# A change to a kernel

A Trainium2 kernel in raw Bass. Each change is traced through the code before it is run; then its result is given, and at the end why.

## The inputs

From the reference program:

~~~python
D_MODEL = 1024
BATCH = 1
SEQ = 256
DEPTH = 2
N_MIXERS = 2
N_POOL_LAYERS = (DEPTH + 1) // 2
N_MLA_LAYERS = DEPTH // 2
POOL_WINDOWS = (2, 4, 8, 16)
N_POOL_GROUPS = len(POOL_WINDOWS)
POOL_GROUP = D_MODEL // N_POOL_GROUPS
N_HEADS = D_MODEL // 128
QK_NOPE_DIM = 128
QK_ROPE_DIM = 64
V_HEAD_DIM = 128
Q_LORA_RANK = 3 * D_MODEL // 8
KV_LORA_RANK = D_MODEL // 8
QK_HEAD_DIM = QK_NOPE_DIM + QK_ROPE_DIM
ROPE_THETA = 10000.0
Q_BLOCK = 128
D_FF = ((8 * D_MODEL // 3 + 255) // 256) * 256
RMS_EPS = 1e-6
DEPTH_2 = 1
MEM_LEN = 256
NSA_HEADS = 8
NSA_KV_HEADS = 2
NSA_HEAD_DIM = 64
NSA_REP = NSA_HEADS // NSA_KV_HEADS
CMP_BLOCK = 32
CMP_STRIDE = 16
SEL_BLOCK = 64
N_SELECT = 16
WINDOW = 512
NSA_WIDTH = NSA_HEADS * NSA_HEAD_DIM
KV_WIDTH = NSA_KV_HEADS * NSA_HEAD_DIM
GMLP_WIDTH = 256
GMLP_GROUPS = 4
GMLP_CHUNK = 128
CONV_WIDTH = 256
CONV_TAPS = 31
MIX_WIDTH = NSA_WIDTH + GMLP_WIDTH + CONV_WIDTH
IN_WIDTH = sum(IN_SPLITS)
XATTN_HEADS = 4
D_FF_2 = 2816
def setup_inputs(seed=0):
    out = dict(first_inputs(seed))
    for name, value in second_inputs(seed + 1).items():
        if name != "x":
            out[name + "_2"] = value
    return out
def setup_inputs(seed=0):
    import zlib
    import numpy as np
    out = dict(_drawn_inputs(seed))
    spreads = {}
    factors = {'norm_mix': 2.823,
     'norm_ffn': 2.699,
     'pool_scale': 2.942,
     'mla_q_norm': 8.0,
     'mla_kv_norm': 8.0,
     'mix_norm_g_2': 3.068,
     'gmlp_ln_g_2': 8.0,
     'gmlp_ln_b_2': 8.0,
     'gmlp_bs_2': 8.0,
     'conv_dw_b_2': 3.306,
     'conv_ln_g_2': 5.937,
     'conv_ln_b_2': 7.751,
     'mix_out_g_2': 3.68,
     'xattn_norm_g_2': 8.0,
     'mem_norm_g_2': 8.0,
     'ffn_norm_g_2': 4.936,
     'ffn_dw_b_2': 5.005,
     'final_norm_g_2': 2.894}
    for name, (base, spread) in spreads.items():
        noise = np.random.default_rng([zlib.crc32(name.encode()), seed]).standard_normal(out[name].shape)
        drawn = base * np.exp(spread * noise) if base else spread * noise
        out[name] = __import__('jax').numpy.asarray(drawn.astype(out[name].dtype))
    for name, factor in factors.items():
        out[name] = (out[name] * factor).astype(out[name].dtype)
    return out
~~~

## The kernel

This version passes the check below. Parts that the changes do not touch are left out, as marked.

~~~python
from contextlib import ExitStack
import numpy as np
import concourse.bass as bass
from concourse import mybir
F32 = mybir.dt.float32
F32R = mybir.dt.float32r
I32 = mybir.dt.int32
ACT = mybir.ActivationFunctionType
ALU = mybir.AluOpType
AX = mybir.AxisListType
P = 128
SEQ = 256
NT = SEQ // P
D = 1024
KD = D // P
# ... lines 16 to 26 left out
ROPE = 64
# ... lines 28 to 35 left out
NSA_HEADS = 8
DH = 64
GROUPS = 2
REP = NSA_HEADS // GROUPS
NSA_SCALE = float(DH) ** -0.5
CMP_BLOCK = 32
CMP_STRIDE = 16
NCMP = (SEQ - CMP_BLOCK) // CMP_STRIDE + 1
CMP_KT = CMP_BLOCK * DH // P
GW = 256
GG = 4
CW_ = 256
TAPS = 31
PAD = TAPS - 1
XHEADS = 4
QUERY_BANK = (5, 1, 0, 1)
XHD = D // XHEADS
XSCALE = float(XHD) ** -0.5
# ... lines 54 to 62 stand in the diff
C_QN, C_KVN = 32, 35
C_MIXN, C_MOUT, C_XN, C_MEMN, C_FN2 = 36, 44, 52, 60, 68
C_CDB = 76
C_CDW = 78
C_PE = C_CDW + 2 * TAPS
# ... lines 68 to 72 left out
K_ID = 0
K_MASK = K_ID + P
# ... lines 75 to 82 stand in the diff
    c[:, K_ID:K_ID + P] = np.eye(P, dtype=np.float32)
    causal = np.where(np.arange(P)[None, :] <= np.arange(P)[:, None], 0.0, NEG).astype(np.float32)
# ... lines 85 to 87 left out
    end = np.arange(NCMP) * CMP_STRIDE + CMP_BLOCK - 1
    ok = (end[None, None, :] <= t[:, :, None]).transpose(1, 0, 2).reshape(P, NT * NCMP)
    c[:, K_CB:K_CB + NT * NCMP] = np.where(ok, 0.0, NEG)
    c[:, K_C01:K_C01 + NT * NCMP] = ok
# ... lines 92 to 99 stand in the diff
        for tok in range(SEQ):
            lo = max(0, tok - win + 1)
# ... lines 102 to 173 left out
def build(nc, w, consts, bands, out):
    blocks = weight_blocks(w)
    names = [b[0] for b in blocks]
    at = {name: names.index(name) for name in names}
# ... lines 178 to 188 left out
    with ExitStack() as ctx:
        def sb(name, shape, dt=F32):
            return ctx.enter_context(nc.sbuf_tensor(name, shape, dt))
        def sem(name):
            return ctx.enter_context(nc.semaphore(name))
# ... lines 194 to 199 left out
        mh = sb("mh", [P, KD, SEQ], F32R)
        ml = sb("ml", [P, KD, SEQ], F32R)
# ... lines 202 to 207 left out
        con = sb("con", [P, NCONST])
# ... lines 209 to 224 left out
        def at_(name, shape, dt=F32, off=None):
            if off is not None:
                cursor[0] = off
            n = 4
            for d in shape[1:]:
                n *= d
            t = nc.alloc_sbuf_tensor_at(name, shape, dt, offset=base + cursor[0])
            cursor[0] += (n + 31) // 32 * 32
            assert cursor[0] <= REGION - 32, (name, cursor[0])
            return t
# ... lines 235 to 257 left out
        XN = 9 * D * 4
# ... lines 259 to 273 left out
        qt = at_("qt", [P, REP, SEQ], off=0)
        kvc = at_("kvc", [P, 2, SEQ])
        vsw = at_("vsw", [P, NT, 2 * P])
        x4 = at_("x4", [P, 2, GROUPS, SEQ])
        fl = at_("fl", [P, 2, CMP_KT, GROUPS, NCMP])
        cw1 = at_("cw1", [P, 2, CMP_KT, DH])
# ... lines 280 to 286 stand in the diff
        gate = at_("gate", [P, NT, 24])
        glf = at_("glf", [24, SEQ])
        acc2 = at_("acc2", [P, HALF])
        yn = at_("yn", [P, NT, D], off=XN)
        e1 = at_("e1", [P, HALF])
# ... lines 292 to 302 stand in the diff
        ws = acc2[:, :]
        cm = [cw1[:, 0, :, :].rearrange("p k d -> p (k d)")[:, 240 * i:240 * i + 240] for i in range(4)]
# ... lines 305 to 308 left out
        bank = [ctx.enter_context(nc.psum_tensor(f"bank{i}", [P, HALF], F32)) for i in range(8)]
# ... lines 310 to 325 left out
        sq_done, rstd_done = sem("sq_done"), sem("rstd_done")
# ... lines 327 to 342 left out
        z_out, ksw_zero = sem("z_out"), sem("ksw_zero")
        z_params = sem("z_params")
        z_ws, ws_loaded, ws_cut = sem("z_ws"), sem("ws_loaded"), sem("ws_cut")
# ... lines 346 to 352 stand in the diff
                                                        sem("vn_done"), sem("mix_mm"), sem("gy_done"))
        ycs_t, cvln_done, cv_a, cy_done = sem("ycs_t"), sem("cvln_done"), sem("cv_a"), sem("cy_done")
        sc_mm, cm_e, pc_done, pc_t, pc_out = (sem("sc_mm"), sem("cm_e"), sem("pc_done"), sem("pc_t"),
                                             sem("pc_out"))
        mask_cut, acc_out, y_nsa = sem("mask_cut"), sem("acc_out"), sem("y_nsa")
        o_cmp, comp_in = sem("o_cmp"), sem("comp_in")
        n_mm, n_max, n_exp, n_t, n_out = sem("n_mm"), sem("n_max"), sem("n_exp"), sem("n_t"), sem("n_out")
        o_all, y_sq, y_rs, y_scaled = sem("o_all"), sem("y_sq"), sem("y_rs"), sem("y_scaled")
# ... lines 361 to 364 left out
        dve_order, pool_order = sem("dve_order"), sem("pool_order")
# ... lines 366 to 378 left out
        def _(sp):
            def load(n):
                _, _, parts = blocks[n]
                if n >= 3:
                    sp.wait_ge(hi_done, n - 2)
                    sp.wait_ge(lo_done, n - 2)
                for v, (ks, cs_), src in parts:
                    sp.dma_start(v(raw[n % 3])[:, ks, cs_], src).then_inc(raw_full[n % 3], 32 // len(parts))
            def ffn(layer):
# ... lines 388 to 390 left out
                def load_gu(s, j, n):
                    slot = raw[s][:, :].rearrange("p (k h c) -> p k h c", k=KD, h=2)
                    sp.wait_ge(hi_done, n - 2)
# ... lines 394 to 397 left out
                def load_d(s, j, m):
                    if not isinstance(m, int) or m >= 3:
                        sp.wait_ge(d_lo, m - 2)
                    sp.dma_start(draw[s][:, :], dn[bass.ds(j * P, P), :]).then_inc(d_full[s], 16)
                for j in range(3):
                    load_gu((n0 + j) % 3, j, n0 + j)
                sp.wait_ge(region_free, layer + 1)
# ... lines 405 to 413 left out
            for t in range(NT):
                sp.dma_start(xt[:, t, :], x_dram[:, t, :]).then_inc(x_loaded, 16)
# ... lines 416 to 431 left out
            def load_rows(part, signal):
                for i, r, src in part:
                    sp.dma_start(prow[i][r:r + src.shape[0], :], src).then_inc(signal, 16)
            load_rows(rows[:EARLY_ROWS], rows_loaded)
            sp.dma_start(memt[:, :, :], mem_dram).then_inc(mem_loaded, 16)
            load_rows(rows[EARLY_ROWS:], late_rows_loaded)
            n = 1
            while n < NB:
                if names[n].startswith("ffn"):
# ... lines 441 to 446 stand in the diff
                for c in range(2):
                    cs_ = slice(c * HALF, (c + 1) * HALF)
                    sp.wait_ge(scaled, NT + 2 * t + c + 1)
                    sp.dma_start(out_dram[:, t, cs_], xn[:, t, cs_]).then_inc(stored, 16)
            sp.wait_ge(stored, 16 * 2 * NT)
        @block.scalar
        def _(act):
            junk_writer = [None]
            def junk_for(signal, count, width):
                if junk_writer[0] is not None:
                    act.wait_ge(*junk_writer[0])
                junk_writer[0] = (signal, count)
                return junk[:, 0:width]
# ... lines 460 to 470 left out
            def squares(q, src, ready, first):
                for t in range(NT):
                    for c in range(2):
                        if ready is not None:
                            act.wait_ge(ready, first + 2 * t + c)
                        act.activation(junk_for(sq_done, 4 * q + 2 * t + c + 1, HALF),
                                       src[:, t, c * HALF:(c + 1) * HALF], ACT.Square, scale=ROOT_D,
                                       accum_out=ss[:, q, t, c:c + 1]).then_inc(sq_done, 1)
# ... lines 479 to 485 left out
            def mem_block(i):
                n = at[f"mem{i}"]
                act.wait_ge(block_used, n + 1)
                src = bank[7][:, :].rearrange("p (a s) -> p a s", a=2)
                if i < 4:
                    dst = km[:, 2 * i:2 * i + 2, :]
                else:
                    dst = vm[:, :, (i - 4) * 256:(i - 3) * 256]
                act.activation(dst, src, ACT.Copy).then_inc(mem_out, 1)
            def after(name):
                hi(at[name] + 3)
            def ffn(layer, before):
# ... lines 498 to 502 left out
                def step(j, i, jj):
# ... lines 504 to 510 left out
                    if layer == 2:
                        for half, dst in ((0, cg[s]), (1, cu[s])):
                            c2 = C_DW + 2 * NF2 + half * STEPS
                            cb = C_DW + 3 * NF2 + half * STEPS
                            act.activation(dst[:, :], b[:, half * SEQ:(half + 1) * SEQ], ACT.Identity,
                                           scale=col[:, bass.ds(j + c2, 1)],
# ... lines 517 to 551 left out
            act.dma_start(posi[:, :], w["positions"].rearrange("a (t p) -> p (a t)", p=P),
                          allow_slow_non_contiguous=True).then_inc(pos_loaded, 16)
# ... lines 554 to 588 left out
            for t in range(NT):
                act.activation(junk_for(mla_sq, t + 1, QLR), ds[:, t, 0:QLR], ACT.Square,
                               accum_out=mst[:, 0, 0, t:t + 1]).then_inc(mla_sq, 1)
# ... lines 592 to 596 left out
            for t in range(NT):
                act.activation(junk_for(mla_sq, t + 3, KVR), ds[:, t, QLR:QLR + KVR], ACT.Square,
                               accum_out=mst[:, 0, 1, t:t + 1]).then_inc(mla_sq, 1)
            after("down2")
            for f in range(4):
                act.wait_ge(cq_t, f // 2 + 1)
                act.activation(xh[:, f, :], bank[4 + f // 2][:, (f % 2) * SEQ:(f % 2 + 1) * SEQ], ACT.Copy,
                               scale=col[:, C_QN + f:C_QN + f + 1]).then_inc(cq_hi, 1)
# ... lines 605 to 676 left out
            act.activation(wst[:, :, :].rearrange("p g t -> p (g t)"), bank[0][:, :], ACT.Copy).then_inc(ws_out, 1)
            act.wait_ge(block_used, at["z_ksw"] + 1)
            act.wait_ge(ksw_zero, 1)
            for g in range(GROUPS):
                rows_ = slice(g * DH, (g + 1) * DH)
                ins = act.activation(ksw[rows_, g, :, :].rearrange("p a s -> p (a s)"), bank[6][rows_, :], ACT.Copy)
            ins.then_inc(z_out, 1)
            after("z_ksw")
            def nsa_exp(b, g):
                t, br, j0, n = BATCHES[b]
                keys = (t + 1) * P
                act.wait_ge(n_max, b + 1)
                if b >= 1:
                    act.wait_ge(n_t, 2 * (b - 1) + g + 1)
                for j in range(n):
                    h = g * REP + j0 + j
                    act.activation(s2[g][:, j * keys:(j + 1) * keys], bank[g][:, j * keys:(j + 1) * keys], ACT.Exp,
                                   scale=NSA_SCALE, bias=nst[:, 1, t, br, h:h + 1],
                                   accum_out=nst[:, 2, t, br, h:h + 1]).then_inc(n_exp, 1)
            def nsa_pt(b, g):
                act.wait_ge(n_t, 2 * b + g + 1)
                if b >= 1:
                    act.wait_ge(o_all, 2 * (b - 1) + g + 1)
                act.activation(p2[g], bank[6][:, :], ACT.Copy).then_inc(n_out, 1)
            def gelu_square(i):
                act.wait_ge(block_used, at[("z_v", "z_u")[i]] + 1)
                act.wait_ge(*((hc_done, 1) if i == 0 else (gz_d, 3)))
                act.activation(e1[:, :], bank[3][:, :], ACT.Square).then_inc(gz_a, 1)
            def gelu_tanh(i):
                act.wait_ge(gz_d, 3 * i + 2)
                act.activation(e1[:, :], e2[:, :], ACT.Tanh, scale=GELU_S).then_inc(gz_a, 1)
            nsa_exp(0, 0)
            act.wait_ge(block_used, at["z_vsw"] + 1)
            act.activation(vsw[:, :, :].rearrange("p a s -> p (a s)"), bank[7][:, :], ACT.Copy).then_inc(z_out, 1)
            after("z_vsw")
            nsa_exp(0, 1)
            act.wait_ge(block_used, at["z_gl"] + 1)
            act.activation(glf[:, :], bank[3][0:24, 0:SEQ], ACT.Tanh, scale=0.5).then_inc(gl_a, 1)
# ... lines 715 to 724 stand in the diff
            nsa_pt(0, 1)
            nsa_exp(1, 1)
            gelu_square(0)
            nsa_pt(1, 0)
# ... lines 729 to 733 left out
            act.wait_ge(cmp_mm, 1)
            hs = bank[2][0:DH, 0:60]
            act.activation(hg[:, 0, :], hs, ACT.Square).then_inc(cmp_a, 1)
            act.wait_ge(cmp_d, 2)
            act.activation(hg[:, 1, :], hg[:, 2, :], ACT.Tanh, scale=GELU_S).then_inc(cmp_a, 1)
            nsa_pt(2, 0)
            nsa_exp(3, 0)
            gelu_square(1)
            nsa_pt(2, 1)
            gelu_tanh(1)
# ... lines 744 to 792 stand in the diff
            split_t(7, xh, C_XN, 0)
            after(f"wout{WOUT_ORDER[3]}")
            def x_q(h):
                act.wait_ge(block_used, at[f"xq{h}"] + 1)
                act.activation(qx[:, 2 * h:2 * h + 2, :].rearrange("p a s -> p (a s)"), bank[QUERY_BANK[h]][:, :], ACT.Copy) \
# ... lines 798 to 835 left out
        def _(dve):
# ... lines 837 to 977 left out
            def after(name):
                lo(at[name] + 3)
# ... lines 980 to 1078 left out
            for i in range(2, 4):
                if i == 2:
                    dve.wait_ge(v_mm, 3)
                else:
                    dve.wait_ge(block_used, at["ukv"] + 1)
# ... lines 1084 to 1117 left out
            residual(2, block_used, at["wo3"] + 1)
            dve.sem_inc(region_free, 1)
            norm(4, 4, C_FFN + 8)
            after("wo3")
            ffn(1, "mem3")
# ... lines 1123 to 1130 stand in the diff
            split_t(5, xh, xl, C_MIXN, 0)
            after("mem5")
            times_rstd()
            after("z_a")
            dve.wait_ge(z_out, 1)
# ... lines 1136 to 1139 left out
            def conv(first, last):
                for k, c in VECTOR_TAPS[first:last]:
                    tap = col[:, C_CDW + 2 * k + c:C_CDW + 2 * k + c + 1]
                    if k == 0:
                        ins = dve.tensor_scalar(yc[:, 0, :], hc[:, 0, 0:SEQ], tap, col[:, C_CDB:C_CDB + 1],
                                                ALU.mult, ALU.add)
                    else:
                        if (k - 1, c) in VECTOR_TAPS:
                            dve.wait_ge(cv_tap, VECTOR_TAPS.index((k - 1, c)) + 1)
                        else:
                            dve.wait_ge(cv_tap_pool, k)
                        ins = dve.scalar_tensor_tensor(out=yc[:, c, :], in0=hc[:, c, k:k + SEQ], scalar=tap,
                                                       in1=yc[:, c, :], op0=ALU.mult, op1=ALU.add)
                    ins.then_inc(cv_tap, 1)
            def nsa_max(b):
                t, br, j0, n = BATCHES[b]
                dve.wait_ge(n_mm, b + 1)
                for g in range(GROUPS):
                    a = g * REP + j0
                    ins = dve.tensor_reduce(nst[:, 0, t, br, a:a + n], bank[g][:, :].rearrange("p (j s) -> p j s", j=n),
                                            AX.X, ALU.max)
                then(ins)
                top, bias = [nst[:, i, t, br, :].rearrange("p (g j) -> p g j", g=GROUPS)[:, :, j0:j0 + n] for i in (0, 1)]
                dve.tensor_scalar(bias, top, -NSA_SCALE, None, ALU.mult).then_inc(n_max, 1)
            def gelu_in(i):
                dve.wait_ge(gz_a, 2 * i + 1)
                dve.tensor_scalar(e3[:, :], e1[:, :], GELU_C, 1.0, ALU.mult, ALU.add).then_inc(gz_d, 1)
                dve.wait_ge(gz_d, 3 * i + 1)
                dve.tensor_tensor(e2[:, :], e3[:, :], bank[3][:, :], ALU.mult).then_inc(gz_d, 1)
            def gelu_out(i):
                dve.wait_ge(gz_a, 2 * i + 2)
                dve.scalar_tensor_tensor(out=(vg, uu)[i], in0=e1[:, :].rearrange("p (t c) -> p t c", t=NT), scalar=1.0,
                                         in1=bank[3][:, :].rearrange("p (t c) -> p t c", t=NT), op0=ALU.add,
                                         op1=ALU.mult).then_inc(gz_d, 1)
                dve.wait_ge(gz_d, 3 * i + 3)
            gv = gate[:, :, :].rearrange("p t (h b) -> p t b h", b=3)
            def acc_evict(t, br):
                dve.wait_ge(o_all, (2, 4, 8, 12)[2 * t + br])
                r = nst[:, 3, t, br, :]
                then(dve.reciprocal(r, nst[:, 2, t, br, :]))
                then(dve.tensor_tensor(r, r, gv[:, t, 1 + br, :], ALU.mult))
                r = r.rearrange("p (h d) -> p h d", d=1).to_broadcast([P, NSA_HEADS, DH])
                dst = (yn[:, t, 0:HALF], acc2[:, :])[br]
                dve.tensor_tensor(dst.rearrange("p (h d) -> p h d", d=DH),
                                  bank[4 + br][:, :].rearrange("p (h d) -> p h d", d=DH), r, ALU.mult) \
                   .then_inc(acc_out, 1)
                if br == 1:
                    dve.wait_ge(acc_out, 2 * t + 2)
                    return dve.tensor_tensor(yn[:, t, 0:HALF], yn[:, t, 0:HALF], acc2[:, :], ALU.add)
            def comp_add(t):
                dve.wait_ge(o_cmp, t + 1)
# ... lines 1191 to 1197 left out
            conv(12, 18)
            after("z_ksw")
            nsa_max(0)
            conv(18, 24)
# ... lines 1202 to 1212 stand in the diff
                              [list(x4[:, a, :, :].ap[0]), [2, CMP_KT], [SEQ, GROUPS], [CMP_STRIDE, NCMP]])
                pe_ = col[:, C_PE + a * CMP_KT:C_PE + (a + 1) * CMP_KT]
                pe_ = bass.AP(pe_.tensor, pe_.offset, [list(pe_.ap[0]), [1, CMP_KT], [0, GROUPS], [0, NCMP]])
# ... lines 1216 to 1222 stand in the diff
            for t in range(NT):
                dve.bn_stats(lst[:, 6 * t:6 * t + 6], vg[:, t, :])
            then(dve.memset(lst[:, 60:61], 0.0))
            for t in range(NT):
# ... lines 1227 to 1241 stand in the diff
            for t in range(NT):
                then(dve.tensor_scalar(vg[:, t, :], vg[:, t, :], lst[:, 12 + 2 * t:13 + 2 * t], lst[:, 20 + t:21 + t],
                                       ALU.subtract, ALU.mult))
            then(dve.tensor_tensor(vg, vg, lng[:, 0, 0:1, :].to_broadcast([P, NT, GW]), ALU.mult))
            dve.tensor_tensor(vg, vg, lng[:, 0, 1:2, :].to_broadcast([P, NT, GW]), ALU.add).then_inc(vn_done, 1)
            then(acc_evict(0, 1))
# ... lines 1248 to 1255 stand in the diff
                return ap.rearrange("p (t h n) -> p t h n", t=NT, h=NSA_HEADS)
            def m2(ap):
                return ap.rearrange("p (a n) -> p a n", n=NCMP)
            def over_heads(c0):
                return con[:, c0:c0 + NT * NCMP].rearrange("p (t a n) -> p t a n", t=NT, a=1) \
# ... lines 1261 to 1279 stand in the diff
            then(dve.tensor_scalar(mx, mx, TINY, None, ALU.max))
            then(dve.reciprocal(mx, mx))
# ... lines 1282 to 1296 stand in the diff
            for t in range(NT):
                then(dve.tensor_scalar(e3[:, t * GW:(t + 1) * GW], bank[3][:, t * GW:(t + 1) * GW],
                                       lst[:, 40 + 2 * t:41 + 2 * t], lst[:, 44 + t:45 + t], ALU.subtract,
                                       ALU.mult))
            then(dve.tensor_tensor(e3v, e3v, lng[:, 1, 0:1, :].to_broadcast([P, NT, GW]), ALU.mult))
            dve.tensor_tensor(e2v, e3v, lng[:, 1, 1:2, :].to_broadcast([P, NT, GW]), ALU.add) \
               .then_inc(cvln_done, 1)
# ... lines 1304 to 1309 stand in the diff
            dve.sem_inc(y_nsa, 1)
            dve.wait_ge(y_rs, 1)
            for t in range(NT):
# ... lines 1313 to 1319 stand in the diff
            for t in range(NT):
                dve.wait_ge(y_rs, 2 + t)
# ... lines 1322 to 1327 stand in the diff
            normalise(7)
            split_t(7, xh, xl, C_XN, 0)
# ... lines 1330 to 1368 left out
        def _(pool):
# ... lines 1370 to 1409 left out
            inverse_rms(5)
            inverse_rms_after_norm()
# ... lines 1412 to 1418 stand in the diff
                .then_inc(ws_loaded, 16)
            pool.wait_ge(ws_loaded, 16)
            w3 = ws.rearrange("p (g s) -> p g s", g=GG)
            pool.affine_select(out=w3, in_=w3, compare_op=ALU.is_ge, fill=0.0, base=0,
                               pattern=[[0, GG], [-1, P]], channel_multiplier=1).then_inc(ws_cut, 1)
            def conv(k0, k1):
                for k in range(k0, k1):
                    tap = col[:, C_CDW + 2 * k + 1:C_CDW + 2 * k + 2]
                    if k == 0:
                        ins = pool.tensor_scalar(yc[:, 1, :], hc[:, 1, 0:SEQ], tap, col[:, C_CDB + 1:C_CDB + 2],
                                                 ALU.mult, ALU.add)
                    else:
                        pool.wait_ge(cv_tap_pool, k)
                        pool.tensor_scalar(tapped[:, :], hc[:, 1, k:k + SEQ], tap, None, ALU.mult) \
                            .then_inc(tapped_done, 1)
                        pool.wait_ge(tapped_done, k)
                        ins = pool.tensor_tensor(yc[:, 1, :], yc[:, 1, :], tapped[:, :], ALU.add)
                    ins.then_inc(cv_tap_pool, 1)
            def layer_norm_rstd(i, src, dst):
                pool.wait_ge(vn_done, 2 if i == 0 else 5)
# ... lines 1439 to 1447 left out
            pool.wait_ge(y_sq, 4)
            then(pool.tensor_scalar(lst[:, 56:60], lst[:, 34:38], 1.0 / 256, 4.0 * EPS, ALU.mult, ALU.add))
            pool.tensor_tensor(lst[:, 50:54], lst[:, 56:60], mhalf[:, 0:4], ALU.pow).then_inc(y_rs, 1)
            for t in range(NT):
                pool.wait_ge(y_sq, 5 + t)
# ... lines 1453 to 1463 left out
        def _(pe):
# ... lines 1465 to 1516 left out
            def mem_block(i, between=None):
                if i > 0:
                    pe.wait_ge(mem_out, i)
                if i < 4:
                    columns(f"mem{i}", 7, mh, ml, between)
                else:
                    tokens(f"mem{i}", 7, 2 * P, mh, ml)
# ... lines 1524 to 1539 left out
            def ffn(layer, e):
# ... lines 1541 to 1543 left out
                def first_up():
                    pe.wait_ge(lo_done, n0 + 1)
                    for of_lo in (False, True):
                        for k in range(KD):
                            pe.wait_ge(t_lo if of_lo else t_hi, KD * e + k + 1)
                            for half in range(2):
                                o = bank[4 + half][:, of_lo * SEQ:(of_lo + 1) * SEQ]
                                a = (2 * k + half) * P
                                for w_ in ((wh,) if of_lo else (wh, wl)):
                                    ins = pe.matmul(o, w_[n0 % 3][:, a:a + P], (xl if of_lo else xh)[:, k, :],
                                                    start=not of_lo and k == 0 and w_ is wh, stop=True,
                                                    skip_group_check=True)
# ... lines 1556 to 1577 left out
                def down_part(jj, t, c, first, last):
                    s = (m0 + jj) % 3
                    return three(bank[2 * t + c][:, :], hh[s][:, t * P:(t + 1) * P], hl[s][:, t * P:(t + 1) * P],
                                 dh[s][:, c * HALF:(c + 1) * HALF], dl[s][:, c * HALF:(c + 1) * HALF],
                                 first, last, skip_group_check=True)
# ... lines 1583 to 1628 left out
            for k in range(KD):
# ... lines 1630 to 1636 left out
                ins = pe.matmul(b[:, o + P:o + P + EDGE], xt[:, 0, ks], bandr[:, e0:e0 + EDGE], start=False, stop=True,
                                skip_group_check=True)
# ... lines 1639 to 1808 left out
            def tokens_half(name, b, t, a_hi, a_lo):
                h_, l_ = weights(name, KD, 2 * P)
                for k in range(KD):
                    ins = three(bank[b][:, t * 2 * P:(t + 1) * 2 * P], a_hi[:, k, t * P:(t + 1) * P],
                                a_lo[:, k, t * P:(t + 1) * P], h_[:, k, :], l_[:, k, :], k == 0, k == KD - 1)
                if t == 1:
                    ins.then_inc(block_used, 1)
# ... lines 1816 to 1835 left out
            def nsa_pv(b, g):
# ... lines 1837 to 1840 left out
                for j in range(n):
                    h = g * REP + j0 + j
                    for kt in range(t + 1):
                        i = j * (t + 1) + kt
                        c = br * P + g * DH
                        ins = pe.matmul(bank[4 + br][:, h * DH:(h + 1) * DH], p2[g][:, i * P:(i + 1) * P],
                                        vsw[:, kt, c:c + DH], start=(g, j0 + j, kt) == (0, 0, 0), stop=kt == t,
                                        skip_group_check=True)
# ... lines 1849 to 1883 left out
            pe.wait_ge(z_out, 6)
# ... lines 1885 to 1890 left out
            pe.wait_ge(z_ws, 48)
# ... lines 1892 to 1895 left out
            ins.then_inc(cmp_mm, 1)
            nsa_turn(1, 1)
            nsa_pv(1, 0)
            pe.wait_ge(gz_d, 3)
# ... lines 1900 to 1903 left out
            tokens_half("z_u", 3, 1, xh, xl)
# ... lines 1905 to 1950 stand in the diff
            for t in range(NT):
                pe.transpose(bank[2][0:120, t * P:(t + 1) * P], cm[3][:, t * 120:(t + 1) * 120], ident).then_inc(pc_t, 1)
# ... lines 1953 to 1972 stand in the diff
            pe.wait_ge(y_scaled, 6)
            turn(yn, 4, range(4))
# ... lines 1975 to 2062 left out
~~~

## The check

Each version is built for the chip and then run in the instruction-level simulator with its race detector on. The run must end, and the outputs must be finite and agree with the reference within bounds. A version can fail by a data race, a semaphore race, a deadlock, NaN or inf, wrong values, a read of memory that it has not written, or a refusal by the build. The simulator fills memory that was never written with NaN and refuses most reads of bytes that still belong to an earlier tile. The race detector takes semaphore waits and drains, with what follows from them, as order. Queue order serves between TensorE's matmuls and transposes, except in the row-tile case below; on another engine it does not order a compute instruction's write after an earlier compute instruction's read, whatever the distance. It also counts as data races, when nothing orders them, two engines on one PSUM bank and 32-partition quadrant, reads included; two matmuls from different row tiles of one tiling mode into one bank and quadrant; and two Pool instructions in which different Q7 cores both read or both write the same 16 partitions, the cores being counted from each operand's start partition. A wait on an engine's compute instruction covers its earlier compute instructions. Most reads of SBUF or PSUM bytes last written under another tensor's name are refused, padding included.

## Change 1, to the kernel above

~~~diff
--- before.py
+++ after.py
@@ -54,9 +54,8 @@
 GELU_C = 0.044715
 GELU_S = float(np.sqrt(2.0 / np.pi))
 WOUT_ORDER = (2, 3, 0, 1)
-POOL_TAPS = 25
-VECTOR_TAPS = ([(k, 0) for k in range(POOL_TAPS)]
-               + [(k, c) for k in range(POOL_TAPS, TAPS) for c in range(2)])
+POOL_TAPS = 18
+VECTOR_TAPS = [(k, 0) for k in range(TAPS)] + [(k, 1) for k in range(POOL_TAPS, TAPS)]
 BATCHES = ((0, 0, 0, 4), (0, 1, 0, 4), (1, 0, 0, 2), (1, 0, 2, 2), (1, 1, 0, 2), (1, 1, 2, 2))
 HEADS_DONE = [sum(GROUPS * x[3] for x in BATCHES[:b]) for b in range(len(BATCHES) + 1)]
 C_MIX0, C_MIX1, C_FFN = 0, 8, 16
@@ -75,8 +74,8 @@
 K_CB = K_MASK + 3 * P
 K_C01 = K_CB + NT * NCMP
 K_INV = K_C01 + NT * NCMP
-K_SEL = K_INV + ROPE // 2
-NCONST = K_SEL + GW
+K_BLK = K_INV + ROPE // 2
+NCONST = K_BLK + NSA_HEADS
 NPOOL = NG * P + NG * EDGE + NG * P
 def constants():
     c = np.zeros((P, NCONST), np.float32)
@@ -92,8 +91,8 @@
     theta = np.float32(10000.0)
     power = np.arange(0, ROPE, 2, dtype=np.float32) / np.float32(ROPE)
     c[:, K_INV:K_INV + ROPE // 2] = (np.float32(1.0) / (theta ** power).astype(np.float32))[None, :]
-    for g in range(GG):
-        c[g, K_SEL + g * GW // GG:K_SEL + (g + 1) * GW // GG] = 1.0
+    for h in range(NSA_HEADS):
+        c[h * NCMP:(h + 1) * NCMP, K_BLK + h] = 0.5
     bands = np.zeros((P, NPOOL), np.float32)
     full = np.zeros((NG, SEQ, SEQ), np.float64)
     for g, win in enumerate(POOL_WINDOWS):
@@ -280,7 +279,7 @@
         cw2 = at_("cw2", [DH, 2, DH])
         hg = at_("hg", [DH, 4, 2 * GROUPS * NCMP])
         kcm = at_("kcm", [P, GROUPS, NCMP])
-        vcs = at_("vcs", [NCMP, GROUPS, DH])
+        hvr = at_("hvr", [DH, NSA_HEADS * NCMP])
         vbd = at_("vbd", [P, NSA_HEADS * DH])
         hc = at_("hc", [P, 2, PAD + SEQ])
         yc = at_("yc", [P, 2, SEQ])
@@ -292,11 +291,11 @@
         e2 = at_("e2", [P, HALF])
         e3 = at_("e3", [P, HALF])
         wst = at_("wst", [P, GG, P])
-        bsr = at_("bsr", [GG, P])
+        bsc = at_("bsc", [P, GG])
         lng = at_("lng", [P, 2, 2, GW])
         p2 = [gain[:, g * HALF:(g + 1) * HALF] for g in range(GROUPS)]
         nst = at_("nst", [P, 4, NT, 2, NSA_HEADS])
-        lst = at_("lst", [P, 64])
+        lst = at_("lst", [P, 80])
         x4_flat = x4[:, :, :, :].rearrange("p a g s -> p (a g s)")
         vg, uu = [x4_flat[:, i * HALF:(i + 1) * HALF].rearrange("p (t c) -> p t c", t=NT) for i in range(2)]
         pct = kvc[:, 0, :]
@@ -346,7 +345,7 @@
         hc_done, cv_tap, cv_tap_pool = sem("hc_done"), sem("cv_tap"), sem("cv_tap_pool")
         shifted, fl_done, cmp_mm, cmp_a, cmp_d, cmp_out = (sem("shifted"), sem("fl_done"), sem("cmp_mm"),
                                                          sem("cmp_a"), sem("cmp_d"), sem("cmp_out"))
-        vbd_zero, vbd_set = sem("vbd_zero"), sem("vbd_set")
+        kcm_zero, vbd_set = sem("kcm_zero"), sem("vbd_set")
         gl_a, gl_t, gl_done = sem("gl_a"), sem("gl_t"), sem("gl_done")
         gz_a, gz_d = sem("gz_a"), sem("gz_d")
         ws_t, ws_out, ln_rs, vn_done, mix_mm, gy_done = (sem("ws_t"), sem("ws_out"), sem("ln_rs"),
@@ -441,6 +440,12 @@
                     ffn(int(names[n][3:]))
                     n += STEPS
                 else:
+                    if n == at["z_kcvc"] + 6:
+                        sp.wait_ge(z_out, 6)
+                        for g in range(GROUPS):
+                            rows_ = slice(g * DH, (g + 1) * DH)
+                            sp.dma_start(x4[0:DH, :, g, :], kvc[rows_, :, :]).then_inc(shifted, 16)
+                            sp.dma_start(x4[DH:P, :, g, 0:SEQ - 1], kvc[rows_, :, 1:SEQ]).then_inc(shifted, 16)
                     load(n)
                     n += 1
             for t in range(NT):
@@ -715,10 +720,6 @@
             after("z_gl")
             act.wait_ge(block_used, at["z_kcvc"] + 1)
             act.activation(kvc[:, :, :].rearrange("p a s -> p (a s)"), bank[2][:, :], ACT.Copy).then_inc(z_out, 1)
-            act.wait_ge(z_out, 6)
-            for g in range(GROUPS):
-                act.dma_start(x4[0:DH, :, g, :], kvc[g * DH:(g + 1) * DH, :, :]).then_inc(shifted, 16)
-                act.dma_start(x4[DH:P, :, g, 0:SEQ - 1], kvc[g * DH:(g + 1) * DH, :, 1:SEQ]).then_inc(shifted, 16)
             nsa_pt(0, 0)
             nsa_exp(1, 0)
             after("z_kcvc")
@@ -744,49 +745,45 @@
             nsa_exp(3, 1)
             after("z_u")
             act.wait_ge(cmp_mm, 2)
-            act.wait_ge(vbd_zero, 1)
+            act.wait_ge(kcm_zero, 1)
             for g in range(GROUPS):
                 rows_ = slice(g * DH, (g + 1) * DH)
                 ins = act.activation(kcm[rows_, g, :], bank[2][rows_, 64:64 + NCMP], ACT.Copy, scale=0.5)
             ins.then_inc(cmp_out, 1)
-            act.activation(vcs[:, :, :], bank[2][0:NCMP, 128:256].rearrange("n (g d) -> n g d", g=GROUPS), ACT.Copy,
-                           scale=0.5).then_inc(cmp_out, 1)
-            act.wait_ge(cmp_out, 2)
-            for h in range(NSA_HEADS):
-                act.dma_start(vbd[h * NCMP:(h + 1) * NCMP, h * DH:(h + 1) * DH], vcs[:, h // REP, :]) \
-                   .then_inc(vbd_set, 16)
+            def y_squares(s, a, b):
+                for t in range(NT):
+                    act.activation(junk_for(y_sq, 2 * s + t - 1, b - a), yn[:, t, a:b], ACT.Square,
+                                   accum_out=lst[:, 32 + 2 * s + t:33 + 2 * s + t]).then_inc(y_sq, 1)
             nsa_pt(3, 0)
             nsa_exp(4, 0)
+            nsa_pt(3, 1)
+            nsa_exp(4, 1)
             act.wait_ge(cm_e, 1)
             act.activation(cm[1], cm[0], ACT.Exp, scale=NSA_SCALE).then_inc(cm_e, 1)
-            nsa_pt(3, 1)
-            nsa_exp(4, 1)
             nsa_pt(4, 0)
+            nsa_exp(5, 0)
+            act.wait_ge(gy_done, GG)
+            y_squares(1, 512, 768)
             mem_block(6)
-            after("mem6")
-            nsa_exp(5, 0)
             nsa_pt(4, 1)
             nsa_exp(5, 1)
             act.wait_ge(pc_t, NT)
             act.activation(pct[0:120, :], bank[2][0:120, 0:SEQ], ACT.Copy).then_inc(pc_out, 1)
             act.wait_ge(cvln_done, 1)
             act.activation(e1[:, :], e2[:, :], ACT.Tanh, scale=0.5).then_inc(cv_a, 1)
+            after("mem6")
             nsa_pt(5, 0)
-            act.wait_ge(gy_done, 2)
             act.wait_ge(cy_done, 1)
-            for s, (a, b) in ((1, (512, 768)), (2, (768, 1024))):
-                for t in range(NT):
-                    act.activation(junk_for(y_sq, 2 * s + t - 1, b - a), yn[:, t, a:b], ACT.Square,
-                                   accum_out=lst[:, 32 + 2 * s + t:33 + 2 * s + t]).then_inc(y_sq, 1)
-            mem_block(7)
-            after("mem7")
+            y_squares(2, 768, 1024)
             nsa_pt(5, 1)
             split_t(6, xh, C_MOUT, 0, range(4, KD))
+            mem_block(7)
             for t in range(NT):
                 act.wait_ge(y_nsa, t + 1)
                 act.activation(junk_for(y_sq, 5 + t, HALF), yn[:, t, 0:HALF], ACT.Square,
                                accum_out=lst[:, 32 + t:33 + t]).then_inc(y_sq, 1)
             split_t(6, xh, C_MOUT, 4, range(4), 4)
+            after("mem7")
             for i in WOUT_ORDER[:3]:
                 after(f"wout{i}")
             squares(7, xt, res_done, 17)
@@ -1123,8 +1120,7 @@
             residual(3, down_done, 3 + 2 * STEPS)
             dve.wait_ge(gain_loaded, 16)
             times_gain()
-            dve.memset(kcm[:, :, :], 0.0)
-            dve.memset(vbd[:, :], 0.0).then_inc(vbd_zero, 1)
+            dve.memset(kcm[:, :, :], 0.0).then_inc(kcm_zero, 1)
             dve.memset(hc[:, :, 0:PAD], 0.0)
             normalise(6)
             after("mem4")
@@ -1202,11 +1198,12 @@
             after("z_vsw")
             conv(24, 26)
             after("z_gl")
-            nsa_max(1)
             dve.wait_ge(gl_t, 1)
             dve.tensor_scalar(gate[:, :, :], bank[3][:, SEQ:SEQ + NT * 24].rearrange("p (t c) -> p t c", t=NT), 1.0, 0.5,
                               ALU.add, ALU.mult).then_inc(gl_done, 1)
             dve.wait_ge(gl_done, 1)
+            nsa_max(1)
+            conv(26, 30)
             dve.wait_ge(shifted, 64)
             for a in range(2):
                 src = bass.AP(x4[:, a, :, :].tensor, x4[:, a, :, :].offset,
@@ -1216,7 +1213,7 @@
                 dve.tensor_tensor(fl[:, a, :, :, :], src, pe_, ALU.add).then_inc(fl_done, 1)
             dve.wait_ge(fl_done, 2)
             after("z_kcvc")
-            conv(26, 29)
+            conv(30, 31)
             gelu_in(0)
             nsa_max(2)
             gelu_out(0)
@@ -1227,15 +1224,23 @@
                 dve.bn_aggr(lst[:, 12 + 2 * t:14 + 2 * t], lst[:, 6 * t:6 * t + 6]).then_inc(vn_done, 1)
             acc_evict(0, 0)
             after("z_v")
-            conv(29, 33)
+            conv(31, 36)
             dve.wait_ge(cmp_a, 1)
             hs = bank[2][0:DH, 0:60]
             dve.tensor_scalar(hg[:, 3, :], hg[:, 0, :], GELU_C, 1.0, ALU.mult, ALU.add).then_inc(cmp_d, 1)
             dve.wait_ge(cmp_d, 1)
             dve.tensor_tensor(hg[:, 2, :], hg[:, 3, :], hs, ALU.mult).then_inc(cmp_d, 1)
             dve.wait_ge(cmp_a, 2)
-            dve.scalar_tensor_tensor(out=hg[:, 3, :], in0=hg[:, 1, :], scalar=1.0, in1=hs, op0=ALU.add,
-                                     op1=ALU.mult).then_inc(cmp_d, 1)
+            half = GROUPS * NCMP
+            dve.scalar_tensor_tensor(out=hg[:, 3, 0:half], in0=hg[:, 1, 0:half], scalar=1.0, in1=hs[:, 0:half],
+                                     op0=ALU.add, op1=ALU.mult).then_inc(cmp_d, 1)
+            def per_head(ap):
+                return ap.rearrange("p (a n) -> p a n", a=1).to_broadcast([DH, REP, NCMP])
+            for g in range(GROUPS):
+                c = half + g * NCMP
+                dve.scalar_tensor_tensor(out=hvr[:, g * REP * NCMP:(g + 1) * REP * NCMP]
+                                         .rearrange("p (a n) -> p a n", a=REP), in0=per_head(hg[:, 1, c:c + NCMP]),
+                                         scalar=1.0, in1=per_head(hs[:, c:c + NCMP]), op0=ALU.add, op1=ALU.mult)                    .then_inc(cmp_d, 1)
             nsa_max(3)
             dve.wait_ge(ln_rs, 1)
             dve.wait_ge(z_params, 64)
@@ -1248,8 +1253,23 @@
             gelu_in(1)
             gelu_out(1)
             after("z_u")
-            conv(33, len(VECTOR_TAPS))
+            conv(36, len(VECTOR_TAPS))
+            dve.wait_ge(cmp_mm, 2)
+            dve.wait_ge(cmp_out, 1)
+            dve.tensor_tensor(vbd[0:120, :].rearrange("p (h d) -> p h d", d=DH),
+                              bank[2][0:120, SEQ:SEQ + DH].rearrange("p (h d) -> p h d", h=1)
+                              .to_broadcast([120, NSA_HEADS, DH]),
+                              con[0:120, K_BLK:K_BLK + NSA_HEADS].rearrange("p (h d) -> p h d", d=1)
+                              .to_broadcast([120, NSA_HEADS, DH]), ALU.mult).then_inc(vbd_set, 1)
             nsa_max(4)
+            dve.wait_ge(mix_mm, 1)
+            dve.wait_ge(z_ws, 48)
+            for g in range(GG):
+                c = g * GW // GG
+                dve.scalar_tensor_tensor(out=yn[:, :, 512 + c:512 + c + GW // GG],
+                                         in0=bank[3][:, :].rearrange("p (t c) -> p t c", t=NT)[:, :, c:c + GW // GG],
+                                         scalar=bsc[:, g:g + 1], in1=uu[:, :, c:c + GW // GG], op0=ALU.add,
+                                         op1=ALU.mult).then_inc(gy_done, 1)
             n240 = NT * NSA_HEADS * NCMP
             dve.wait_ge(sc_mm, 1)
             def m3(ap):
@@ -1261,19 +1281,15 @@
                     .to_broadcast([P, NT, NSA_HEADS, NCMP])
             def per_row(ap):
                 return ap.rearrange("p (a b) -> p a b", b=1).to_broadcast([P, NT * NSA_HEADS, NCMP])
-            mx = lst[:, 24:24 + 16]
+            mx = lst[:, 64:80]
             for g in range(GROUPS):
                 bias = con[:, K_CB:K_CB + NT * NCMP].rearrange("p (t a n) -> p t a n", t=NT, a=1) \
                     .to_broadcast([P, NT, REP, NCMP])
-                c = g * n240 // GROUPS
-                sc_g = bank[2][:, c:c + n240 // GROUPS].rearrange("p (t h n) -> p t h n", t=NT, h=REP)
+                sc_g = bank[2][:, 0:n240].rearrange("p (t h g n) -> p t h g n", t=NT, h=REP, g=GROUPS)[:, :, :, g, :]
                 then(dve.tensor_tensor(m3(cm[2])[:, :, g * REP:(g + 1) * REP, :], sc_g, bias, ALU.add))
             then(dve.tensor_reduce(mx, m2(cm[2]), AX.X, ALU.max))
             dve.tensor_tensor(m2(cm[0]), m2(cm[2]), per_row(mx), ALU.subtract).then_inc(cm_e, 1)
-            dve.wait_ge(mix_mm, 1)
-            for t in range(NT):
-                dve.tensor_tensor(yn[:, t, 512:768], bank[3][:, t * GW:(t + 1) * GW], uu[:, t, :],
-                                  ALU.mult).then_inc(gy_done, 1)
+            nsa_max(5)
             dve.wait_ge(cm_e, 2)
             then(dve.tensor_tensor(m3(cm[2]), m3(cm[1]), over_heads(K_C01), ALU.mult))
             then(dve.tensor_reduce(mx, m2(cm[2]), AX.X, ALU.add))
@@ -1282,15 +1298,13 @@
             then(dve.tensor_tensor(mx.rearrange("p (t h) -> p t h", t=NT), mx.rearrange("p (t h) -> p t h", t=NT),
                                    gv[:, :, 0, :], ALU.mult))
             dve.tensor_tensor(m2(cm[3]), m2(cm[2]), per_row(mx), ALU.mult).then_inc(pc_done, 1)
-            nsa_max(5)
-            acc_evict(1, 0)
             dve.wait_ge(ycs_t, 1)
             for t in range(NT):
                 dve.bn_stats(lst[:, 6 * t:6 * t + 6], bank[3][:, t * CW_:(t + 1) * CW_])
             then(dve.memset(lst[:, 60:61], 0.0))
             for t in range(NT):
                 dve.bn_aggr(lst[:, 40 + 2 * t:42 + 2 * t], lst[:, 6 * t:6 * t + 6]).then_inc(vn_done, 1)
-            after("mem6")
+            acc_evict(1, 0)
             dve.wait_ge(ln_rs, 2)
             e3v = e3[:, :].rearrange("p (t c) -> p t c", t=NT)
             e2v = e2[:, :].rearrange("p (t c) -> p t c", t=NT)
@@ -1304,6 +1318,7 @@
             dve.wait_ge(cv_a, 1)
             dve.scalar_tensor_tensor(out=yn[:, :, 768:1024], in0=e1[:, :].rearrange("p (t c) -> p t c", t=NT),
                                      scalar=1.0, in1=e2v, op0=ALU.add, op1=ALU.mult).then_inc(cy_done, 1)
+            after("mem6")
             for t in range(NT):
                 ins = comp_add(t)
                 ins.then_inc(comp_in, 1)
@@ -1313,7 +1328,6 @@
                 for i, a, b in ((1, 512, 768), (2, 768, 1024)):
                     dve.tensor_scalar(yn[:, t, a:b], yn[:, t, a:b], lst[:, 48 + 2 * i + t:49 + 2 * i + t], None,
                                       ALU.mult).then_inc(y_scaled, 1)
-            after("mem7")
             dve.wait_ge(comp_in, NT)
             acc_evict(1, 1).then_inc(y_nsa, 1)
             split_t(6, xh, xl, C_MOUT, 0, range(4, KD))
@@ -1322,6 +1336,7 @@
                 dve.tensor_scalar(yn[:, t, 0:HALF], yn[:, t, 0:HALF], lst[:, 48 + t:49 + t], None, ALU.mult) \
                    .then_inc(y_scaled, 1)
             split_t(6, xh, xl, C_MOUT, 4, range(4), 4)
+            after("mem7")
             for i in WOUT_ORDER[:2]:
                 after(f"wout{i}")
             residual(4, block_used, at[f"wout{WOUT_ORDER[3]}"] + 1)
@@ -1412,7 +1427,7 @@
             pool.wait_ge(down_done, 3 + 2 * STEPS)
             pool.dma_start(cw1[:, :, :, :], w["cmp_w1_2"][0].rearrange("a (k p) d -> p a k d", p=P)).then_inc(z_ws, 16)
             pool.dma_start(cw2[:, :, :], w["cmp_w2_2"][0].rearrange("a p d -> p a d")).then_inc(z_ws, 16)
-            pool.dma_start(bsr[:, :], w["gmlp_bs_2"][0]).then_inc(z_ws, 16)
+            pool.dma_start(bsc[:, :], w["gmlp_bs_2"][0].rearrange("g t -> t g"),allow_slow_non_contiguous=True).then_inc(z_ws, 16)
             for i, name in enumerate(("gmlp_ln_g_2", "gmlp_ln_b_2", "conv_ln_g_2", "conv_ln_b_2")):
                 pool.dma_start(lng[:, i // 2, i % 2, :], w[name][0:1, :].to_broadcast([P, GW])).then_inc(z_params, 16)
             pool.dma_start(ws.rearrange("p (g s) -> p g s", g=GG), w["gmlp_ws_2"][0].rearrange("g t s -> t g s")) \
@@ -1905,46 +1920,42 @@
             nsa_turn(2, 1)
             nsa_pv(2, 0)
             tokens_half("mem6", 7, 0, mh, ml)
-            pe.wait_ge(cmp_d, 3)
+            pe.wait_ge(cmp_d, 5)
             for g in range(GROUPS):
                 pe.matmul(bank[2][g * DH:(g + 1) * DH, 64:64 + NCMP], cw2[:, 0, :], hg[:, 3, g * NCMP:(g + 1) * NCMP],
                           start=True, stop=True)
-            for g in range(GROUPS):
-                ins = pe.matmul(bank[2][0:NCMP, 128 + g * DH:128 + (g + 1) * DH],
-                                hg[:, 3, 30 + g * NCMP:30 + (g + 1) * NCMP], cw2[:, 1, :], start=True, stop=True)
+            ins = pe.matmul(bank[2][0:120, SEQ:SEQ + DH], hvr[:, :], cw2[:, 1, :], start=True, stop=True)
             ins.then_inc(cmp_mm, 1)
             nsa_pv(2, 1)
             nsa_scores(4)
             nsa_turn(3, 0)
-            pe.wait_ge(cmp_out, 2)
-            for g in range(GROUPS):
-                for t, j in ((t, j) for t in range(NT) for j in range(REP)):
-                    c = ((g * NT + t) * REP + j) * NCMP
-                    ins = pe.matmul(bank[2][:, c:c + NCMP], qt[:, j, t * P:(t + 1) * P], kcm[:, g, :], start=True, stop=True)
-            ins.then_inc(sc_mm, 1)
+            pe.wait_ge(vn_done, 3)
+            pe.wait_ge(gz_d, 6)
+            for g in range(GG):
+                c = g * GW // GG
+                ins = pe.matmul(bank[3][:, :].rearrange("p (t c) -> p t c", t=NT)[:, :, c:c + GW // GG], wst[:, g, :],
+                                vg[:, :, c:c + GW // GG], start=True, stop=True, skip_group_check=True)
+            ins.then_inc(mix_mm, 1)
             nsa_turn(3, 1)
             nsa_pv(3, 0)
-            pe.wait_ge(vn_done, 3)
-            pe.wait_ge(gz_d, 6)
-            for t in range(NT):
-                pe.matmul(bank[3][:, t * GW:(t + 1) * GW], bsr[:, :], con[0:GG, K_SEL:K_SEL + GW], start=True, stop=False,
-                          skip_group_check=True)
-                for g in range(GG):
-                    o = t * GW + g * GW // GG
-                    ins = pe.matmul(bank[3][:, o:o + GW // GG], wst[:, g, :], vg[:, t, g * GW // GG:(g + 1) * GW // GG], start=False,
-                                    stop=g == GG - 1, skip_group_check=True)
-            ins.then_inc(mix_mm, 1)
+            pe.wait_ge(cmp_out, 1)
+            pe.wait_ge(vbd_set, 1)
+            for t, j in ((t, j) for t in range(NT) for j in range(REP)):
+                c = (t * REP + j) * GROUPS * NCMP
+                ins = pe.matmul(bank[2][:, c:c + GROUPS * NCMP], qt[:, j, t * P:(t + 1) * P],
+                                kcm[:, :, :].rearrange("p g n -> p (g n)"), start=True, stop=True)
+            ins.then_inc(sc_mm, 1)
             nsa_pv(3, 1)
             nsa_scores(5)
             nsa_turn(4, 0)
-            tokens_half("mem6", 7, 1, mh, ml)
-            pe.wait_ge(gy_done, 2)
+            pe.wait_ge(gy_done, GG)
             pe.wait_ge(cv_tap, len(VECTOR_TAPS))
             for t in range(NT):
                 for c in range(2):
                     ins = pe.transpose(bank[3][:, t * CW_ + c * P:t * CW_ + (c + 1) * P],
                                        yc[:, c, t * P:(t + 1) * P], ident)
             ins.then_inc(ycs_t, 1)
+            tokens_half("mem6", 7, 1, mh, ml)
             nsa_turn(4, 1)
             nsa_pv(4, 0)
             pe.wait_ge(pc_done, 1)
@@ -1953,20 +1964,21 @@
             pe.wait_ge(mem_out, 7)
             tokens_half("mem7", 7, 0, mh, ml)
             nsa_pv(4, 1)
+            def nsa_comp(t):
+                pe.matmul(bank[2 + t][:, :], pct[0:120, t * P:(t + 1) * P], vbd[0:120, :], start=True, stop=True) \
+                  .then_inc(o_cmp, 1)
             nsa_turn(5, 0)
-            tokens_half("mem7", 7, 1, mh, ml)
+            pe.wait_ge(pc_out, 1)
+            nsa_comp(0)
             nsa_turn(5, 1)
             nsa_pv(5, 0)
-            pe.wait_ge(pc_out, 1)
             pe.wait_ge(cvln_done, 1)
-            pe.wait_ge(vbd_set, 16 * NSA_HEADS)
-            for t in range(NT):
-                pe.matmul(bank[2 + t][:, :], pct[0:120, t * P:(t + 1) * P], vbd[0:120, :], start=True, stop=True) \
-                  .then_inc(o_cmp, 1)
+            nsa_comp(1)
             nsa_pv(5, 1)
             pe.wait_ge(comp_in, NT)
             pe.wait_ge(y_scaled, 4)
             turn(yn, 0, range(4, KD))
+            tokens_half("mem7", 7, 1, mh, ml)
             pe.wait_ge(t_lo, KD * 6 + 4)
             row_block("wout2", 2, xh, xl, True, False, (1,), False)
             row_block("wout3", 3, xh, xl, False, False, (1,), False)
~~~

### Trace

1. Hunks in order.
- `POOL_TAPS` 25 to 18; `VECTOR_TAPS` is all of column 0, then (18..30, 1).
- `K_SEL` becomes `K_BLK`, 8 columns of 0.5 blocks.
- `vcs` becomes `hvr`; `bsr` becomes `bsc`; `lst` grows to 80.
- `vbd_zero` becomes `kcm_zero`.
- The four `x4` DMAs move from act to SP, before `load(z_kcvc+6)`.
- Act: the `vbd` DMAs go; `y_squares` is split; exp, transpose copies, `mem_block` and `after` calls are reordered.
- DVE: only `kcm` is cleared; the gate precedes `nsa_max(1)`; conv ranges, `hvr`, `vbd`, `gy`, the score view, `mx` and the mem hooks change.
- Pool: transposed `bsc` load.
- PE: `hvr` matmul, merged scores, mix without the bias matmul, `nsa_comp` split, mem halves moved.

2. Taps. `VECTOR_TAPS` has 31+13 = 44 entries. Trip (1,0) waits cv_tap 1, (15,0) waits 15, (30,0) waits 30. Index 31 is (18,1): (17,1) is absent, so it waits `cv_tap_pool` 18, which Pool reaches after k=0..17. (19,1) waits 32 and (30,1) waits 43. The ranges 12-18-24-26-30-31-36-44 leave no gap. Pool's conv calls are left out. In the passing version, index 26 = (25,1) stood before the first `vn_done`, so all Pool taps had to precede `layer_norm_rstd(0)`. With the same structure, 18 arrives in time.

3. Can SP hang at the moved DMAs? Before them SP has passed `load(kcvc+5)`, needing hi_done and lo_done of kcvc+3. These are completed by `after("z_gl")` on act and DVE. Act runs that before the `kvc` copy raising z_out to 6; DVE runs it before waiting `shifted`. The DMAs then give 4*16 = 64. No cycle. The copies of `kvc` are ordered by z_out 6, and DVE's `shifted` wait precedes every `vg` write over `x4`.

4. Does the gate before `nsa_max(1)` hang? It delays n_max 2 until gl_t. Act's `nsa_exp(1, 0)` follows the `kvc` copy. A cycle would need PE to wait on batch 1's exponentials before the gate transpose. Those PE lines are left out, so this stays a small risk.

5. `hvr`. `cmp_d` reaches 1, 2, 3 (key half), 4, 5. `c = half + g*NCMP` gives 30 and 45, the value columns. Each write fills g*60..g*60+59, so all 120 columns are written. Each op has one PSUM operand. Overwriting `hg[:, 3]` after its read is safe: act's Tanh waited cmp_d 2 and DVE waits cmp_a 2. PE waits 5, and M=120, K=64, N=64 fits one bank.

6. `vbd`. The matmul puts value row (h,n) at partition h*15+n, columns 256..319. DVE multiplies by `K_BLK`, 0.5 only in block h, writing all [0:120, 512]. The memset is unnecessary because PE reads only `vbd[0:120, :]`. Act also reads bank 2 for `kcm`; DVE waits `cmp_out` 1, issued by the last of those copies, so the reads do not collide. PE touches bank 2 again only after `vbd_set` 1.

7. Scores. `kcm` is zero outside its diagonal blocks through `kcm_zero`. One K=128 product per (t,j) writes 30 columns: c=0, 120 at t=1 j=0, and 210 last, ending at 240. Columns are (t h g n), matching DVE's view. Old columns 0:60 were read before cmp_d 5, 64:79 before cmp_out, and 256:320 before vbd_set.

8. Mix. PE waits vn_done 3 and gz_d 6, so `vg` is final and bank 3's GELU reads are over. Four matmuls write [P,2,64] each with start=True. The Trainium skill's PSUM page says that start clears bits across the bank and not data; nothing accumulates, so earlier groups survive. DVE computes (mix + `bsc[:, g]`) * `uu`, the same bias now per partition token. `bsc` is [128,4] from a [4,128] source, and DVE waits z_ws 48, all three loads. gy_done reaches 4, which act and PE await. PE's transposes into bank 3 therefore follow those reads.

9. `lst`. Early `y_squares(1)` writes columns 34 and 35, which the old `mx` 24:40 would have overlapped. The new `mx` is 64:80, within 80. Counts: s=1 gives y_sq 1, 2; s=2 gives 3, 4; the last halves 5, 6. The `junk_for` numbers agree. Pool's wait for 4 covers columns 34..37.

10. Cross-engine walk. DVE's `vbd` step needs cmp_mm 2, which PE issues after cmp_d 5; act's `kcm` copy needs the same. PE then runs scores(4), turn(3,0) and mix. Act's pt(3,0) and exp(4,0) need n_max 5, given after `vbd`. PE's turn(3,1) and pv(3,0) need n_out 7, then sc_mm is issued. Act's pt(3,1) and exp(4,1) stand before its cm_e 1 wait, so PE's scores(5) is not held by that wait. DVE issues gy, cm_e 1 and `nsa_max(5)`, whose scores need no cm_e.

11. Continuation. Act's exp gives cm_e 2, then pt(4,0), exp(5,0), gy_done 4 and `mem_block(6)`. PE's second mem6 half follows gy_done and cv_tap 44, both independent of act's mem copy. turn(4,1) needs n_out of (4,0), issued by act before `mem_block(6)`. mem7 waits mem_out 7, which follows. DVE's `acc_evict(1, 0)` needs o_all 8, from pv(3,1). Act's Tanh needs cvln_done, and DVE's cy_done needs cv_a; neither waits on mem7.

12. Tail. `nsa_comp(0)` waits pc_out, so act has read bank 2; `nsa_comp(1)` waits cvln_done, so bank 3 is free. pv(5,1) needs act's pt(5,1), after `y_squares(2)` and cy_done. DVE then gives comp_in 2 and y_scaled 4. PE transposes and finishes mem7; act's `mem_block(7)` after its split finds it. DVE's y_nsa increments do not need mem7. `after("mem7")` prepares wout0, while wout2 and wout3 are ready through the hooks of z_u and mem6. No cycle.

13. Space. `hvr` is 480 bytes against 512, `bsc` 32 against 512, `lst` 64 more: less in total, and `yn` keeps its fixed offset. New tensors are written before being read: `hvr` by DVE, `bsc` by DMA after down_done.

14. No printed line gives a fault. The riskiest access is DVE's read of bank 2 for `vbd` beside act's `kcm` copy, closed by `dve.wait_ge(cmp_out, 1)`. Remaining doubt lies in the omitted Pool conv calls and the gate's PE order. The forecast is a pass.

Verdict before the run: it passes the check (chance of passing: 82 in 100).

### Result

The version passed the check. It also gave the right result on a Trainium2 chip.

## Why change 1 passed

A near version failed with a data race:

~~~text
RaceCondition: Single-core race (core 0)
WRITE(lst_134) without proper synchronization with prior op WRITE(lst_134) which is Activation instruction #417, but this WRITE is only synchronized with Activation instructions through #413.
Prior Instruction I-1447 : ACT Activation wait:S[sq_done]>=28 out=[dt.float32@junk_set:[[512, 128], [1, 256]], dt.float32@lst_134_set+34:[[64, 128], [1, 1]]] in=[dt.float32@yn_126_set+512:[[2048, 128], [1, 256]], 0, 1, 0] func=ActivationFunctionType.Square  update:S[y_sq]++1
[cut]
~~~

From that version to this one:

~~~diff
--- before.py
+++ after.py
@@ -296,5 +296,5 @@
         p2 = [gain[:, g * HALF:(g + 1) * HALF] for g in range(GROUPS)]
         nst = at_("nst", [P, 4, NT, 2, NSA_HEADS])
-        lst = at_("lst", [P, 64])
+        lst = at_("lst", [P, 80])
         x4_flat = x4[:, :, :, :].rearrange("p a g s -> p (a g s)")
         vg, uu = [x4_flat[:, i * HALF:(i + 1) * HALF].rearrange("p (t c) -> p t c", t=NT) for i in range(2)]
@@ -1282,5 +1282,5 @@
             def per_row(ap):
                 return ap.rearrange("p (a b) -> p a b", b=1).to_broadcast([P, NT * NSA_HEADS, NCMP])
-            mx = lst[:, 24:24 + 16]
+            mx = lst[:, 64:80]
             for g in range(GROUPS):
                 bias = con[:, K_CB:K_CB + NT * NCMP].rearrange("p (t a n) -> p t a n", t=NT, a=1) \
~~~

Act's early `y_squares(1, 512, 768)` makes `lst` live at columns 34 and 35 while DVE is still working on the compressed softmax. Its only waits are `act.wait_ge(gy_done, GG)` and the `junk_for` one. DVE reuses `mx` after `dve.wait_ge(cm_e, 2)` and waits for no `y_sq` there. What keeps them apart is `mx = lst[:, 64:80]`, with `lst = at_("lst", [P, 80])` giving it room.

The near version kept `lst[:, 24:24 + 16]`, columns 24 to 39. Its message names the activation that writes `lst` + 34 with `S[y_sq]++1`. Counting act's instructions back from #417: `nsa_exp(5, 0)` gives two (416, 415), `nsa_pt(4, 0)` one (414), so #413 is the `cm[1]` Exp that raises `cm_e` to 2. The later write is therefore likely DVE's second `tensor_reduce(mx, ...)` with ALU.add. The first reduction is ordered before #417, since act waits `cm_e` 1.

Before the change, act's squares waited `cy_done`, which DVE raises after its last use of `mx`; that protected the shared columns. The rule comes from the message and the stated check: two engines' writes to the same bytes need a semaphore between them.

The trace in hindsight. The forecast was right. Step 9 decided it: it set columns 34 and 35 against the old 24:40 and closed on 64:80, though it did not walk the order that makes the overlap a race. Step 14 ranked the `vbd` read of bank 2 higher.

False: step 10, "Act's pt(3,0) and exp(4,0) need n_max 5". `nsa_pt(3, 0)` waits `n_t` 7 and `o_all` 5; only `nsa_exp(4, 0)` waits `n_max` 5. Step 1, "only `kcm` is cleared": `dve.memset(hc[:, :, 0:PAD], 0.0)` also stays.

Steps 2, 3, 4, 10, 11 and 12 leaned on left-out Pool, PE or block-order lines. The pass settles the doubts over Pool's conv calls and the gate's order in this build; the chip run gave the right result.

To carry over. When a statistics write on one engine is moved earlier, list every column of the shared scratch tile that another engine still uses as a temporary, and check for disjoint columns or a semaphore in each direction.
